# A change to a kernel

A Trainium2 kernel in raw Bass. Each change is traced through the code before it is run; then its result is given, and at the end why.

## The inputs

From the reference program:

~~~python
D_MODEL = 1024
BATCH = 1
SEQ = 256
DEPTH = 1
N_HEADS_ATTN = 8
HEAD_DIM = 64
ATTN_WIDTH = N_HEADS_ATTN * HEAD_DIM
MOBA_BLOCK = 256
MOBA_TOPK = 3
Q_CHUNK = 32
ROPE_THETA = 500000.0
ROT_DIM = HEAD_DIM // 4
CONV_WIDTH = 512
CONV_K = 3
N_BRANCH = 2
IN_COLS = 3 * ATTN_WIDTH + 3 * CONV_WIDTH + N_BRANCH * D_MODEL
N_GROUPS = 4
EXPERTS_PER_GROUP = 8
N_EXPERTS = N_GROUPS * EXPERTS_PER_GROUP
TOPK_IN_GROUP = 2
D_EXPERT = 512
MOE_BLOCK = 128
N_MOD = 6
EPS = 1e-6
PLE_DIM = 256
HG_HEADS = 4
HG_DK = 128
HG_DV = 128
HG_KW = HG_HEADS * HG_DK
HG_VW = HG_HEADS * HG_DV
HG_CHUNK = 64
FOX_HEADS = 8
FOX_DH = 64
FOX_W = FOX_HEADS * FOX_DH
FOX_BLOCK = 128
D_FF = ((-(-8 * D_MODEL // 3) + 255) // 256) * 256
OFF_HG_Q = 0
OFF_HG_F = OFF_HG_Q + HG_KW
OFF_HG_I = OFF_HG_F + HG_KW
OFF_HG_G = OFF_HG_I + HG_VW
OFF_FOX_Q = OFF_HG_G + HG_VW
OFF_FOX_K = OFF_FOX_Q + FOX_W
OFF_FOX_V = OFF_FOX_K + FOX_W
OFF_FOX_F = OFF_FOX_V + FOX_W
OFF_GATE = OFF_FOX_F + FOX_HEADS
def setup_inputs(seed=0):
    out = dict(first_inputs(seed))
    for name, value in second_inputs(seed + 1).items():
        if name != "x":
            out[name + "_2"] = value
    return out
def setup_inputs(seed=0):
    import zlib
    import numpy as np
    out = dict(_drawn_inputs(seed))
    spreads = {}
    factors = {'g_norm1': 4.88,
     'g_norm2': 12.185,
     'g_q': 38.724,
     'g_k': 33.949,
     'conv_b': 37.905,
     'b_rg': 200.0,
     'b_re': 64.0,
     'norm_mix_g_2': 5.412,
     'hg_lb_logits_2': 8.0,
     'hg_onorm_g_2': 31.927,
     'fox_q_norm_g_2': 168.137,
     'fox_k_norm_g_2': 184.277,
     'norm_ffn_g_2': 23.02,
     'norm_ple_g_2': 200.0,
     'p_2': 10.075,
     'w_ple_gate_2': 21.269,
     'w_ple_proj_2': 10.056,
     'fox_f_bias_2': 7.11}
    for name, (base, spread) in spreads.items():
        noise = np.random.default_rng([zlib.crc32(name.encode()), seed]).standard_normal(out[name].shape)
        drawn = base * np.exp(spread * noise) if base else spread * noise
        out[name] = __import__('jax').numpy.asarray(drawn.astype(out[name].dtype))
    for name, factor in factors.items():
        out[name] = (out[name] * factor).astype(out[name].dtype)
    return out
~~~

## The kernel

This version passes the check below. Parts that the changes do not touch are left out, as marked.

~~~python
from contextlib import ExitStack
import concourse.bass as bass
from concourse import mybir
import numpy as np
F32 = mybir.dt.float32
I32 = mybir.dt.int32
F32R = mybir.dt.float32r
ALU = mybir.AluOpType
ACT = mybir.ActivationFunctionType
AX = mybir.AxisListType
P = 128
D = 1024
KD = D // P
T = 256
TT = T // P
HEADS = 8
DH = 64
# ... lines 18 to 23 left out
EXPERTS = GROUPS * PER_GROUP
ROUTES = GROUPS + EXPERTS
PAIRS = EXPERTS // 2
# ... lines 27 to 32 left out
HG = 4
EPS = 1e-6
SCALE = DH ** -0.5
BIG = 1e30
COL = 512
SLOTS = 6
SLOT = KD * COL
LEVELS = [64, 32, 16, 8, 4, 2, 1]
SC = 3 * P
C_IDENT = 0
C_ONES = C_IDENT + P
# ... lines 44 to 46 left out
C_CAUSAL = C_SIN + TT * HALF
C_BEFORE = C_CAUSAL + SC
C_UPTO = C_BEFORE + P
C_LEVEL = C_UPTO + P
C_IOTA = C_LEVEL + len(LEVELS) * P
C_ALL = C_IOTA + CAP
# ... lines 53 to 60 left out
def constant_table():
# ... lines 62 to 65 left out
    causal = np.where(i[None, :] <= i[:, None], 0.0, -BIG)
# ... lines 67 to 76 left out
    for table, at in ((np.cos(angle), C_COS), (np.sin(angle), C_SIN)):
        c[:, at:at + TT * HALF] = table.reshape(TT, P, HALF).transpose(1, 0, 2).reshape(P, TT * HALF)
    return c
class Rotation:
    def __init__(self, psum, first, count, order, done, free, released, uncounted=()):
        self.psum, self.first, self.count, self.done, self.free = psum, first, count, done, free
        self.index = {name: n for n, name in enumerate(order)}
# ... lines 84 to 97 left out
    def claim(self, pe, name):
        assert self.index[name] == self.claimed, (name, self.order[self.claimed])
        self.claimed += 1
        if self.index[name] >= self.count:
            pe.wait_ge(*self.released[self.order[self.index[name] - self.count]])
        return self.bank(name)
    def ready(self, engine, name):
        engine.wait_ge(self.done, self.done_at[name])
        return self.bank(name)
# ... lines 107 to 109 left out
def two_blocks(nc, A, consts, out):
    with ExitStack() as ctx:
# ... lines 112 to 117 left out
        def sem(name):
            if name not in sems:
                sems[name] = ctx.enter_context(nc.semaphore(name))
            return sems[name]
        ps = ctx.enter_context(nc.psum_tensor("ps", [P, 8, 512], F32))
        ring = sb("ring", [P, SLOTS, SLOT])
        cst = sb("cst", [P, C_ALL])
# ... lines 125 to 135 left out
        sp = sb("sp", [P, 4, SC])
        pT = sb("pT", [P, 2, SC])
        acc = sb("acc", [P, 2, COL])
# ... lines 139 to 144 left out
        fz = sb("fz", [P, 4, TT * HEADS])
# ... lines 146 to 168 left out
        ident = cst[:, C_IDENT:C_IDENT + P]
        ones = cst[:, C_ONES:C_ONES + P]
        causal = cst[:, C_CAUSAL:C_CAUSAL + SC]
        before = cst[:, C_BEFORE:C_BEFORE + P]
        upto = cst[:, C_UPTO:C_UPTO + P]
# ... lines 174 to 176 left out
        SECOND = {"": 0, "_b": 1}
        def pc(name, at=0, n=None):
            a = PARAM_AT[name] + at
            return pcol[:, a:a + (dict(PARAM_ROWS)[name] if n is None else n)]
        def part(at, tiles):
            return arena[:, at * T:(at + tiles) * T]
# ... lines 183 to 187 left out
        qT = part(12, 4).rearrange("p (c t) -> p c t", t=T)
        kT = part(16, 4).rearrange("p (c t) -> p c t", t=T)
# ... lines 190 to 195 left out
        pT_flat = flat(pT[:, :, :], "p a b -> p (a b)")
# ... lines 197 to 206 left out
        S = part(0, 1).rearrange("p (t c) -> p t c", t=TT)
# ... lines 208 to 221 left out
        SCRATCH = 2
        khT = xbT
        bT = uT_flat[:, 0:HG * T].rearrange("p (h t) -> p h t", h=HG)
# ... lines 225 to 237 stand in the diff
        hsq = [ya_flat[:, n * P:(n + 1) * P] for n in range(HG * TT)]
        ACTP = 2 * T
        act_lead = [flat(twin["gates"][:, :, :], "p t c -> p (t c)")[:, m * ACTP:(m + 1) * ACTP] for m in range(8)]
        act_lead += [flat(twin["ya"][:, :, :, :], "p a c t -> p (a c t)")[:, m * ACTP:(m + 1) * ACTP] for m in range(3)]
        act_rest = [twin["arena"][:, m * ACTP:(m + 1) * ACTP] for m in range(11)]
# ... lines 243 to 254 left out
        UNITS2 = [f"{name}{u}" for name in ("fq", "hf", "hq", "fk", "fv", "hi", "hg") for u in range(2)]
# ... lines 256 to 258 left out
        dense_order += [f"wo{c}{t}" for c, t in WO] + [f"moe{n}" for n in range(4)]
        dense_order += UNITS2 + [f"pa_b{t}{h}" for t, h in TH] + [f"pb_b{t}{h}" for t, h in TH]
# ... lines 261 to 278 stand in the diff
        ADA_ORDER = [0, 1, 2, 3, 6, 7, 8, 9, 4, 5, 10, 11]
        ADA_PE = (0, 1, 2, 3, 4, 5, 10, 11)
# ... lines 281 to 283 left out
        for name in UNITS1:
# ... lines 285 to 290 left out
            if name in ADA_AT:
                small_order.append(f"ada{ADA_AT[name]}")
            if name in ARAW_AT:
                small_order.append(f"araw{ARAW_AT[name]}")
        small_order += ["ada10", "araw11", "ada11", "mt00", "mt01", "mt10", "mt11", "x1t00", "x1t01", "rb",
# ... lines 296 to 303 stand in the diff
        for name in UNITS2:
            if (name, "mid") in ATT2_AT:
                small_order += att2[ATT2_AT[name, "mid"]]
            if name == "fq0":
                small_order.append("fox")
            if name == "fq1":
                small_order.append("rsb")
            if name == "fk0":
# ... lines 312 to 322 stand in the diff
        small_order += ["mt_b00", "mt_b01", "mt_b10", "mt_b11"]
        small_order += [f"xf{t}{h}" for t, h in TH]
        small_order += [f"at{m}" for m in range(FFN_CHUNKS - 2)] + ["ppt", f"at{FFN_CHUNKS - 2}"]
        small_order += [f"pp{t}{h}" for t, h in TH] + [f"at{FFN_CHUNKS - 1}"] + [f"xp{t}{h}" for t, h in TH]
# ... lines 327 to 336 left out
        for tag in ("", "_b"):
            for n in range(4):
                for t in range(TT):
                    dense_released[f"gate{tag}{n}{t}"] = sem("gates_ready"), TT * n + t + 1 + 8 * SECOND[tag]
            for n, (t, h) in enumerate(TH):
                dense_released[f"pa{tag}{t}{h}"] = sem("pa_done"), n + 1 + 4 * SECOND[tag]
                dense_released[f"pb{tag}{t}{h}"] = sem("pb_done"), n + 1 + 4 * SECOND[tag]
# ... lines 344 to 353 left out
        for n, (t, h) in enumerate(TH):
# ... lines 355 to 357 left out
            for tag in ("", "_b"):
                small_released[f"mt{tag}{t}{h}"] = sem("merged_rest"), n + 1 + 4 * SECOND[tag]
            for i, name in enumerate(("xm", "xf", "xp")):
                small_released[f"{name}{t}{h}"] = sem("norm_rest"), TT * KD * i + 4 * n + 4
        for u in range(2):
            small_released[f"ho{u}"] = sem("ho_read"), u + 1
            small_released[f"yt{u}"] = sem("hy_rest"), u + 1
            for tag in ("", "_b"):
                small_released[f"tq{tag}{u}"] = sem("qT_ready"), u + 1 + 2 * SECOND[tag]
                small_released[f"tk{tag}{u}"] = sem("kT_ready"), u + 1 + 2 * SECOND[tag]
# ... lines 368 to 375 left out
                small_released[f"pt{tag}{h}"] = sem("pT_ready"), h + 1 + HEADS * SECOND[tag]
# ... lines 377 to 381 left out
        small = Rotation(ps, 4, 4, small_order, sem("small_done"), [sem(f"small_free{b}") for b in range(4)],
                         small_released)
# ... lines 384 to 387 left out
        def cols(w, at, n=COL):
            return w[:, at:at + n].rearrange("(k p) n -> p k n", p=P)
        def rows_of(w, at=0, n=None):
# ... lines 391 to 412 left out
        def weights(name, slot, loads, unit, size=SLOT):
# ... lines 414 to 466 left out
        DOWN = []
# ... lines 468 to 481 left out
        M = {name: m for m, name in enumerate(split_chunks)}
# ... lines 483 to 493 left out
        def lead_home(m):
# ... lines 495 to 500 left out
            at = 3 if m < 14 else 1
            return at, ring_r[:, at, :]
        def lead_holds(m):
            if m in IN_ARENA:
                return small_after(IN_ARENA[m])
            first = {0: small_after("araw2"), 1: small_after("araw1"), 14: (sem("moe_w3_used"), PAIRS),
# ... lines 507 to 527 left out
        def lead_w(m, at, n=COL):
            return lead_home(m)[1][:, at:at + n]
        def rest_w(m, at, n=COL):
# ... lines 531 to 538 left out
        def _(sp_):
# ... lines 540 to 544 left out
            sp_.dma_start(cst[:, 0:C_FIRST], consts[:, 0:C_FIRST]).then_inc(sem("first_in"), 16)
            load("ada0")
            sp_.dma_start(x[:, :, :], A["x"][0].rearrange("(t p) d -> p t d", p=P)).then_inc(sem("x_in"), 16)
            for name in loads1[1:]:
                load(name)
                if name == "k":
                    sp_.dma_start(cst[:, C_FIRST:], consts[:, C_FIRST:]).then_inc(sem("cst_in"), 16)
# ... lines 552 to 579 left out
        def _(pool):
            nc.gpsimd.memset(uT[:, :, 0:2], 0.0).then_inc(sem("pad_ready"), 1)
            pool.dma_start(br[:, 0:GROUPS], A["b_rg"].to_broadcast([P, GROUPS])).then_inc(sem("route_in"), 16)
            pool.dma_start(br[:, GROUPS:], A["b_re"].to_broadcast([P, EXPERTS])).then_inc(sem("route_in"), 16)
            pool.dma_start(wr[:, :, 0:GROUPS], A["w_rg"][0].rearrange("(k p) n -> p k n", p=P)).then_inc(sem("route_in"), 16)
            pool.dma_start(wr[:, :, GROUPS:], A["w_re"][0].rearrange("(k p) n -> p k n", p=P)).then_inc(sem("route_in"), 16)
            pool.dma_start(wfox[:, :, :], cols(w_in2, 3584, HEADS)).then_inc(sem("fox_in"), 16)
            pool.dma_start(fbias[:, :], A["fox_f_bias_2"].to_broadcast([P, HEADS])).then_inc(sem("fox_in"), 16)
            def rest_weights(m):
                if len(halves(m)) == 2:
                    w, rest, lead = halves(m)[1]
                    pool.wait_ge(sem("w_lead"), lead_done[m + 1])
                    for a in (0, HALF_SLOT // 2):
# ... lines 593 to 615 stand in the diff
                    small.ready(pool, "yt1")
                    pool.dma_start(prows, A["p_2"][0, 0].rearrange("(t p) n -> p t n", p=P)).then_inc(sem("p_in"), 16)
            for m in range(M["pproj"], len(split_chunks)):
                rest_weights(m)
        @block.tensor
        def _(pe):
            mm = nc.tensor.matmul
# ... lines 623 to 626 left out
            def weights_ready(m, at):
                if at < HALF_SLOT:
                    pe.wait_ge(sem("w_rest_a"), m + 1)
                else:
                    pe.wait_ge(sem("w_rest_b"), rest_pool[m] + 1 + (at >= HALF_SLOT + HALF_SLOT // 2))
# ... lines 632 to 642 left out
            def channel_tiles(name, chunk_name, u, h_ready):
                m = M[chunk_name]
                o = dense.claim(pe, name)
                for j in range(2):
                    at = (2 * u + j) * P
# ... lines 648 to 674 left out
            def modulation(c):
                o = small.claim(pe, f"ada{c}")
                if c in ADA_PE:
                    pe.wait_ge(sem("acc_act"), ADA_PE.index(c) + 1)
# ... lines 679 to 691 left out
            def head_transposes(name, row, ready, count):
                pe.wait_ge(sem(ready), count)
                for u in range(2):
                    o = small.claim(pe, f"{name}{u}")
                    for j in range(2):
                        for t in range(TT):
                            c = 2 * u + j
                            last = nc.tensor.transpose(o[:, j * T + t * P:j * T + (t + 1) * P],
                                                       row[:, t, c * P:(c + 1) * P], ident)
                    last.then_inc(small.done, 1)
            def scores(tag, h):
                o = small.claim(pe, f"qk{tag}{h}")
# ... lines 704 to 709 stand in the diff
            def probs_transposes(tag, h):
                o = small.claim(pe, f"pt{tag}{h}")
                pe.wait_ge(sem("probs_ready"), h + 1 + HEADS * SECOND[tag])
# ... lines 713 to 715 left out
            def weighted_values(tag, h):
                o = small.claim(pe, f"pv{tag}{h}")
                pe.wait_ge(sem("pT_ready"), h + 1 + HEADS * SECOND[tag])
                a = DH * (h % 2)
                p = pT[:, h % 2, :]
                mm(o[a:a + DH, 0:P], lhsT=vrow[:, 0, h * DH:(h + 1) * DH], rhs=p[:, 0:P], start=True, stop=True)
                for t in range(TT):
# ... lines 723 to 741 stand in the diff
                    else:
                        weighted_values(tag, h)
            def merged_transposes(tag, t):
                for h in range(2):
                    pe.wait_ge(sem("merged_ready"), 2 * t + h + 1 + 4 * SECOND[tag])
# ... lines 747 to 754 left out
            nc.tensor.transpose(o[:, 0:KD], prow[0:KD, :], ident[0:KD, 0:KD]).then_inc(small.done, 1)
            pe.wait_ge(sem("params_in"), 16 * (len(PARAM_ROWS) - 1))
            o = small.claim(pe, "params")
            nc.tensor.transpose(o[:, 0:PARAM_N], prow[0:PARAM_N, :], ident[0:PARAM_N, 0:PARAM_N]).then_inc(small.done, 1)
# ... lines 759 to 788 left out
            def out_rows(tag, c, t):
                m = M[f"wo{tag}{c}"]
                o = dense.claim(pe, f"wo{tag}{c}{t}")
                for k in range(KD):
                    pe.wait_ge(sem("merged_rest"), 2 * t + k // 4 + 1 + 4 * SECOND[tag])
# ... lines 794 to 868 left out
            def pair_of_experts(i, done, ahead, signal, base):
# ... lines 870 to 888 left out
                for half, Y in enumerate((HA, HB)):
# ... lines 890 to 894 left out
                    last.then_inc(sem(f"moe_ys{half}_done"), 1)
                pe.wait_ge(sem("moe_st_ready"), i + done + 1)
                for half in range(2):
                    pe.wait_ge(sem(f"moe_ys{half}_ready"), i + done + 1)
# ... lines 899 to 934 left out
            def level(name):
                n = level_names.index(name)
# ... lines 937 to 955 stand in the diff
                pe.wait_ge(*rows_ready("hi", 1))
                for t in range(TT):
                    o = small.claim(pe, f"ho{t}")
                    for h in range(HG):
                        into, v = o[:, h * P:(h + 1) * P], irow[:, :, h * P:(h + 1) * P]
# ... lines 961 to 969 left out
            for name in UNITS2:
# ... lines 971 to 973 left out
                else:
                    at = ATT2_AT.get((name, "mid"))
# ... lines 976 to 980 left out
                    token_factors()
                if name == "fk0":
# ... lines 983 to 993 stand in the diff
                if (name, "end") in ATT2_AT:
                    attention_step("_b", att2[ATT2_AT[name, "end"]])
# ... lines 996 to 998 left out
            pe.wait_ge(sem("values_rest"), 2 * HEADS)
# ... lines 1000 to 1045 left out
            def down_tile(f, t):
                c = f // 4
                m, first = M[f"down{c}"], DOWN[c][0]
                for h in range(2):
                    at = (f - first) * D + h * COL
# ... lines 1051 to 1076 left out
        def _(act_):
# ... lines 1078 to 1092 left out
                af(pT[:, h % 2, :], src[:, 0:SC], ACT.Copy).then_inc(sem("pT_ready"), 1)
# ... lines 1094 to 1125 left out
            def norm_leads(name, gain_name, units):
                for t, h in units:
                    src = small.ready(act_, f"{name}{t}{h}")
                    for j in range(4):
                        k = 4 * h + j
                        af(lead_h[:, k, t * P:(t + 1) * P], src[:, j * P:(j + 1) * P], ACT.Identity,
                           scale=pc(gain_name, k, 1)).then_inc(sem("norm_lead"), 1)
# ... lines 1133 to 1153 left out
            def modulation_out(c):
                src = small.ready(act_, f"ada{c}")
                if c in ADA_ROWS:
                    half = c % 2
                    into = (ga1b if c < 6 else ga2b)[:, half * COL:(half + 1) * COL]
# ... lines 1159 to 1176 left out
            for k in range(KD):
                af(lead_h[:, k, :], xnT[:, k, :], ACT.Identity, bias=mod[:, k:k + 1],
                   scale=scale1[:, k:k + 1]).then_inc(sem("h1_lead"), 1)
# ... lines 1180 to 1228 left out
            af(r1[:, 6, :], r1[:, 5, :], ACT.Exp).then_inc(sem("second_exp_ready"), 1)
            def experts(rounds, done, ahead):
                def tokens_out(count):
                    act_.wait_ge(sem("moe_gather0_done"), count)
                    for k in range(4):
                        af(xs[:, k, :], GA[:, k * P:(k + 1) * P], ACT.Identity, scale=scale2[:, k:k + 1],
                           bias=mod[:, 3 * KD + k:3 * KD + k + 1]).then_inc(sem("moe_xs0_ready"), 1)
# ... lines 1236 to 1258 left out
            def decay(n):
                act_.wait_ge(sem("diff_ready"), n + 1)
                af(E[n % 2], E[n % 2], ACT.Exp).then_inc(sem("decay_ready"), 1)
            for unit in UNITS2:
# ... lines 1263 to 1274 left out
                elif name == "hf":
                    if u == 0:
                        act_.wait_ge(sem("fox_abs_ready"), 1)
                        af(fz[:, 2, :], fz[:, 1, :], ACT.Exp, scale=-1.0).then_inc(sem("fox_exp_ready"), 1)
                        act_.wait_ge(sem("fox_exp_ready"), 1)
# ... lines 1280 to 1285 stand in the diff
                        af(QE[0], QE[0], ACT.Ln).then_inc(sem("logf_ready"), 1)
                    act_.wait_ge(sem("hq_scaled"), u + 1)
                    af(two_tiles(QE[1], u), two_tiles(qhT, u), ACT.Tanh, scale=0.5).then_inc(sem("hq_tanh"), 1)
                elif name == "hg":
                    src = dense.ready(act_, unit)
                    af(sg[:, u, :], src, ACT.Tanh, scale=rs[:, 3, u:u + 1]).then_inc(sem("hg_tanh"), 1)
                else:
                    n = int(name[-1])
                    src = dense.ready(act_, unit)
                    af(gates[:, u, n * COL:(n + 1) * COL], src, ACT.Tanh, scale=rs[:, 3, u:u + 1]).then_inc(sem("gates_ready"), 1)
                if unit == "fq1":
                    src = small.ready(act_, "rsb")
                    af(rsb, src[:, 0:T], ACT.Copy).then_inc(sem("rsb_ready"), 1)
# ... lines 1299 to 1318 stand in the diff
                        af(ya_l[:, :, t * P:(t + 1) * P], src.rearrange("p (c t) -> p c t", t=P), ACT.Identity,
                           scale=oghalf[:, 0:1]).then_inc(sem("hy_lead"), 1)
# ... lines 1321 to 1340 left out
            for m in range(FFN_CHUNKS):
                lead_weights(M["ffn0"] + m + 1)
                for t in range(TT):
# ... lines 1344 to 1347 left out
                    af(fsil[t], src[:, 0:T], ACT.Silu, scale=rs[:, 4, t:t + 1]).then_inc(sem("fsil_ready"), 1)
# ... lines 1349 to 1376 left out
        def _(dve):
            v = nc.vector
            chain = [0]
            def link(ins):
                chain[0] += 1
                ins.then_inc(sem("dve_chain"), 1)
                dve.wait_ge(sem("dve_chain"), chain[0])
            def mark(ins):
                chain[0] += 1
                ins.then_inc(sem("dve_chain"), 1)
            def settle():
                dve.wait_ge(sem("dve_chain"), chain[0])
            def release(ins, banks, name):
                ins.then_inc(*banks.freed(name))
                dve.wait_ge(*banks.released[name])
# ... lines 1392 to 1407 left out
            def head_norm(row, n, rope, signal):
# ... lines 1409 to 1423 left out
                t4 = [rtmp[:, i, :].rearrange("p (t h r) -> p t h r", t=TT, h=HEADS) for i in range(4)]
                for dst, a, b in ((0, x1, c4), (1, x2, s4), (2, x2, c4), (3, x1, s4)):
                    mark(v.tensor_tensor(t4[dst], a, b, ALU.mult))
# ... lines 1427 to 1444 stand in the diff
                    else:
                        release(ins, small, f"qk{tag}{h}")
                v.tensor_scalar(aneg[:, h, :], amax[:, h, :], -SCALE, None, ALU.mult).then_inc(sem("max_ready"), 1)
            def normalise(tag, h):
                dve.wait_ge(sem("exp_ready"), 2 * h + 2 + 2 * HEADS * SECOND[tag])
# ... lines 1450 to 1453 left out
            def values_rest(tag, h, y_lead, y_rest):
                src = small.ready(dve, f"pv{tag}{h}")
                dve.wait_ge(sem("values_lead"), h + 1 + HEADS * SECOND[tag])
                a = DH * (h % 2)
                v.tensor_tensor(y_rest[a:a + DH, h // 2, :], src[a:a + DH, 0:T],
                                y_lead[a:a + DH, h // 2, :].bitcast(F32), ALU.subtract).then_inc(sem("values_rest"), 1)
# ... lines 1460 to 1463 left out
            def rest_weights(m):
                w, rest, lead = halves(m)[0]
                dve.wait_ge(sem("w_lead"), lead_done[m] + 1)
                v.tensor_tensor(rest, w, lead.bitcast(F32), ALU.subtract).then_inc(sem("w_rest_a"), 1)
            def gated_a(tag, t, h):
                src = dense.ready(dve, f"pa{tag}{t}{h}")
                dve.wait_ge(sem("gates_ready"), TT * h + t + 1 + 8 * SECOND[tag])
                g = gates[:, t, h * COL:(h + 1) * COL]
                v.scalar_tensor_tensor(g, g, 1.0, src, ALU.add, ALU.mult).then_inc(sem("pa_done"), 1)
            def gated_b(tag, t, h):
                src = dense.ready(dve, f"pb{tag}{t}{h}")
                n = 2 * t + h + 1 + 4 * SECOND[tag]
                dve.wait_ge(sem("gates_ready"), TT * (2 + h) + t + 1 + 8 * SECOND[tag])
                g = gates[:, t, D + h * COL:D + (h + 1) * COL]
                into = merged[:, t, h * COL:(h + 1) * COL]
# ... lines 1479 to 1481 left out
                v.tensor_tensor(into, into, g, ALU.add).then_inc(sem("merged_ready"), 1)
            def merged_rests(tag, t):
                for h in range(2):
                    src = small.ready(dve, f"mt{tag}{t}{h}")
                    dve.wait_ge(sem("merged_lead"), 2 * t + h + 1 + 4 * SECOND[tag])
# ... lines 1487 to 1518 left out
            def modulation(c):
                slot = arrived(dve, f"ada{c}")
                small.ready(dve, f"ada{ADA_ORDER[acc_n[c] - 2]}")
                into, w = ada_acc(c), wide(slot)
# ... lines 1523 to 1561 left out
            for n in range(HEADS + 4):
# ... lines 1563 to 1568 left out
                    u = n - 4
                    src = dense.ready(dve, f"bg{u}")
                    v.tensor_tensor(two_tiles(ybT, u), pair(src), two_tiles(xbT, u), ALU.mult).then_inc(sem("yb_ready"), 1)
# ... lines 1572 to 1578 stand in the diff
                    conv(2 * (n - 2))
                    conv(2 * (n - 2) + 1)
                if n in (7, 8):
# ... lines 1582 to 1611 left out
            for n, (c, t) in enumerate(WO):
# ... lines 1613 to 1617 left out
                into = x[:, t, c * COL:(c + 1) * COL]
                v.tensor_tensor(into, into, wo_tmp, ALU.add).then_inc(sem("x1_ready"), 1)
# ... lines 1620 to 1630 left out
            index = cst[:, C_IOTA:C_IOTA + EXPERTS].unsqueeze(1)
# ... lines 1632 to 1686 left out
            def experts(first_round, rounds, done, ahead):
# ... lines 1688 to 1697 left out
                with dve.Fori(0, PAIRS * rounds) as i:
# ... lines 1699 to 1706 left out
                    for half, Y in enumerate((HA, HB)):
                        dve.wait_ge(sem(f"moe_ys{half}_done"), i + done + 1)
                        v.tensor_tensor(ys[:, half * COL:(half + 1) * COL], Y, ga2b[:, half * COL:(half + 1) * COL],
                                        ALU.mult).then_inc(sem(f"moe_ys{half}_ready"), 1)
# ... lines 1711 to 1733 left out
            v.scalar_tensor_tensor(fz[:, 1, :], fz[:, 3, :], -1.0, fz[:, 3, :], ALU.mult, ALU.max).then_inc(sem("fox_abs_ready"), 1)
            link(v.tensor_scalar(fz[:, 0, :], fz[:, 3, :], 0.0, None, ALU.min))
            dve.wait_ge(*rows_ready("fq", 1))
# ... lines 1737 to 1743 left out
            rest_weights(M["hq"])
            hf_scaled(1)
# ... lines 1746 to 1755 stand in the diff
            v.tensor_scalar(khT, fg, -0.5, 0.5, ALU.mult, ALU.add).then_inc(sem("fg_ready"), 1)
            rest_weights(M["fk"])
            dve.wait_ge(sem("logf_ready"), 1)
# ... lines 1759 to 1769 left out
            for u in range(2):
                dve.wait_ge(sem("hq_tanh"), u + 1)
                link(v.scalar_tensor_tensor(two_tiles(qhT, u), two_tiles(QE[1], u), 1.0, two_tiles(qhT, u), ALU.add, ALU.mult))
# ... lines 1773 to 1779 stand in the diff
                    mark(v.tensor_tensor(d[:, :, 0:P], b[:, :, P - 1:P].to_broadcast([P, HG, P]), b[:, :, 0:P],
                                    ALU.subtract))
                    last = v.tensor_copy(d[:, :, P:T], b[:, :, P:T])
                else:
                    m = int(name[3:])
                    b, d = (z.rearrange("p h (n two m) -> p (h n) two m", two=2, m=m) for z in (bT, E[n % 2]))
                    mid = b[:, :, 0, m - 1:m].to_broadcast([P, HG * T // (2 * m), m])
                    mark(v.tensor_tensor(d[:, :, 0, :], mid, b[:, :, 0, :], ALU.subtract))
# ... lines 1788 to 1809 stand in the diff
                release(v.scalar_tensor_tensor(sg[:, u, :], sg[:, u, :], 1.0, src, ALU.add, ALU.mult), dense, f"hg{u}")
            dve.wait_ge(sem("scores_zeroed"), 1)
            n_levels = len(level_names)
            for step in range(n_levels + 1):
# ... lines 1814 to 1825 stand in the diff
                    gate_out(step - 8)
            scores_out(n_levels - 1)
            def hgrn_rows():
                for t in range(TT):
                    src = small.ready(dve, f"ho{t}")
                    dve.wait_ge(sem("hsq_ready"), HG * (t + 1))
# ... lines 1832 to 1843 left out
            def hgrn_rests():
                for t in range(TT):
                    src = small.ready(dve, f"yt{t}")
                    dve.wait_ge(sem("hy_lead"), t + 1)
                    v.scalar_tensor_tensor(ya_r[:, :, t * P:(t + 1) * P], src.rearrange("p (c t) -> p c t", t=P), oghalf[:, 0:1],
# ... lines 1849 to 1863 stand in the diff
            rest_weights(M["pb_b"])
            for t, h in TH:
                gated_a("_b", t, h)
# ... lines 1867 to 1875 stand in the diff
                src = dense.ready(dve, f"wo_b{c}{t}")
                into = x[:, t, c * COL:(c + 1) * COL]
                v.scalar_tensor_tensor(into, src, 0.5, into, ALU.mult, ALU.add).then_inc(sem("x3_ready"), 1)
# ... lines 1879 to 1907 left out
            for n, (t, h) in enumerate(TH):
                src = dense.ready(dve, f"down{t}{h}")
                into = x[:, t, h * COL:(h + 1) * COL]
                v.tensor_tensor(into, into, src, ALU.add).then_inc(sem("x4_ready"), 1)
# ... lines 1912 to 1916 left out
            for n, (c, t) in enumerate(WO):
                dve.wait_ge(sem("ple_tanh"), n + 1)
                into = x[:, t, c * COL:(c + 1) * COL]
                link(v.scalar_tensor_tensor(th[n % 2], th[n % 2], 1.0, pph[:, t, c * COL:(c + 1) * COL], ALU.add, ALU.mult))
                v.tensor_tensor(into, into, th[n % 2], ALU.add).then_inc(sem("out_ready"), 1)
# ... lines 1922 to 1940 left out
~~~

## The check

Each version is built for the chip and then run in the instruction-level simulator with its race detector on. The run must end, and the outputs must be finite and agree with the reference within bounds. A version can fail by a data race, a semaphore race, a deadlock, NaN or inf, wrong values, a read of memory that it has not written, or a refusal by the build. The simulator fills memory that was never written with NaN and refuses most reads of bytes that still belong to an earlier tile.

## Change 1, to the kernel above

~~~diff
--- before.py
+++ after.py
@@ -225,13 +225,14 @@
         qhT = ring[:, SCRATCH, 0:4 * T].rearrange("p (h t) -> p h t", h=HG)
         irow = ring[:, SCRATCH, 4 * T:8 * T].rearrange("p (t c) -> p t c", t=TT)
         yrow = ring[:, SCRATCH, 8 * T:12 * T].rearrange("p (t c) -> p t c", t=TT)
-        fmask = ring[:, SCRATCH, 12 * T:12 * T + SC]
         rsb = ring[:, SCRATCH, 14 * T:15 * T]
         ya_flat = flat(ya[:, :, :, :], "p a c t -> p (a c t)")
         E = [ya[:, n, :, :] for n in range(2)]
         G16 = gates_flat.rearrange("p (n t) -> p n t", t=T)
         QE = [G16[:, 4 * n:4 * n + 4, :] for n in range(2)]
-        KE = [G16[:, 8 + 4 * n:12 + 4 * n, :] for n in range(2)]
+        KE = [part(0, 4).rearrange("p (h t) -> p h t", t=T),
+              ring[:, SCRATCH, 8 * T:12 * T].rearrange("p (h t) -> p h t", t=T)]
+        QL = [ring[:, SCRATCH, (12 + 2 * n) * T:(14 + 2 * n) * T] for n in range(2)]
         sg = ga2b[:, :].rearrange("p (t c) -> p t c", t=TT)
         scT = flat(ybT[:, :, :], "p c t -> p (c t)").rearrange("p (n t) -> p n t", t=P)
         scX = pT_flat[:, 0:HG * P].rearrange("p (h t) -> p h t", t=P)
@@ -261,18 +262,18 @@
         dense_order += [f"wo_b{c}{t}" for c, t in WO]
         dense_order += [f"ffn{m}{t}" for m in range(FFN_CHUNKS) for t in range(TT)]
         dense_order += [f"down{t}{h}" for t, h in TH] + [f"ple{c}{t}" for c, t in WO]
-        def attention_names(n, tag, bias):
+        def attention_names(n, tag):
             names = []
             if n < HEADS:
-                names += [f"bias{n}"] * bias + [f"qk{tag}{n}"]
+                names.append(f"qk{tag}{n}")
             if 0 <= n - 2 < HEADS:
                 names.append(f"pt{tag}{n - 2}")
             if 0 <= n - 3 < HEADS:
                 names.append(f"pv{tag}{n - 3}")
             return names
         ATT_STEPS = HEADS + 3
-        att1 = [attention_names(n, "", False) for n in range(ATT_STEPS)]
-        att2 = [attention_names(n, "_b", True) for n in range(ATT_STEPS)]
+        att1 = [attention_names(n, "") for n in range(ATT_STEPS)]
+        att2 = [attention_names(n, "_b") for n in range(ATT_STEPS)]
         ATT1_AT = {unit: n for n, unit in enumerate(UNITS1[UNITS1.index("xb1"):][:ATT_STEPS])}
         ADA_AT = {"v0": 6, "cg0": 7, "bg1": 8, "gate01": 9, "gate20": 4, "gate30": 5}
         ARAW_AT = {"gate11": 4, "gate21": 5, "gate31": 10}
@@ -296,8 +297,8 @@
                         "x1t10", "lgt0", "x1t11", "lgt1", "rank"]
         n_block1 = len(small_order)
         level_names = ["cross"] + [f"lev{m}" for m in LEVELS] + ["diag"]
-        level_units = {n: ["cross"] if n == "cross" else [n + "a", n + "b"] for n in level_names}
-        LEVEL_AT = {unit: n for n, unit in enumerate(UNITS2[UNITS2.index("fk1"):][:len(level_names)])}
+        level_units = {n: [n] if n != "diag" else ["diaga", "diagb"] for n in level_names}
+        LEVEL_AT = {unit: n for n, unit in enumerate(UNITS2[UNITS2.index("fv0"):][:len(level_names)])}
         places = [(unit, half) for unit in UNITS2[UNITS2.index("gate_b10"):] for half in ("mid", "end")]
         ATT2_AT = {place: n for n, place in enumerate(places[:ATT_STEPS])}
         small_order += [f"xm{t}{h}" for t, h in TH]
@@ -312,11 +313,11 @@
                 small_order += ["tq_b0", "tq_b1"]
             if name in LEVEL_AT:
                 small_order += level_units[level_names[LEVEL_AT[name]]]
-            if name == "hi0":
+            if name == "hg0":
                 small_order += ["tk_b0", "tk_b1"]
-            if name == "gate_b10":
+            if name == "gate_b11":
                 small_order += ["ho0", "ho1"]
-            if name == "gate_b20":
+            if name == "gate_b21":
                 small_order += ["yt0", "yt1"]
             if (name, "end") in ATT2_AT:
                 small_order += att2[ATT2_AT[name, "end"]]
@@ -593,23 +594,11 @@
                         b = a + HALF_SLOT // 2
                         nc.gpsimd.tensor_tensor(rest[:, a:b], w[:, a:b], lead[:, a:b].bitcast(F32),
                                                 ALU.subtract).then_inc(sem("w_rest_b"), 1)
-            def decayed_keys(n):
-                pool.wait_ge(sem("decay_ready"), n + 1)
-                if n >= 2:
-                    small.ready(pool, level_units[level_names[n - 2]][-1])
-                nc.gpsimd.tensor_tensor(KE[n % 2], khT, E[n % 2], ALU.mult).then_inc(sem("ke_ready"), 1)
             for m in range(M["fq"]):
                 rest_weights(m)
             dense.ready(pool, "pb11")
             nc.gpsimd.memset(scT, 0.0).then_inc(sem("scores_zeroed"), 1)
-            for m in range(M["fq"], M["fv"] + 1):
-                rest_weights(m)
-            decayed_keys(0)
-            for n in range(1, len(level_names) - 1):
-                decayed_keys(n)
-                if n % 2 == 1:
-                    rest_weights(M["fv"] + (n + 1) // 2)
-            for m in range(M["gate_b2"], M["pproj"]):
+            for m in range(M["fq"], M["pproj"]):
                 rest_weights(m)
                 if m == M["pb_b"]:
                     dense.ready(pool, "gate_b31")
@@ -704,6 +693,16 @@
                 pe.wait_ge(sem("qT_ready"), h // 4 + 1 + 2 * SECOND[tag])
                 pe.wait_ge(sem("kT_ready"), h // 4 + 1 + 2 * SECOND[tag])
                 a = DH * (h % 2)
+                if SECOND[tag]:
+                    pe.wait_ge(sem("fox_c_ready"), 1)
+                    first, second = (fz[:, 0, t * HEADS + h:t * HEADS + h + 1].to_broadcast([P, P]) for t in range(TT))
+                    for n, (t, s) in enumerate(((0, 0), (1, 0), (1, 1))):
+                        into = o[:, n * P:(n + 1) * P]
+                        mm(into, lhsT=qT[a:a + DH, h // 2, t * P:(t + 1) * P], rhs=kT[a:a + DH, h // 2, s * P:(s + 1) * P],
+                           start=True, stop=False)
+                        mm(into, lhsT=first, rhs=ones if s else upto, start=False, stop=s == 0)
+                    mm(o[:, 2 * P:SC], lhsT=second, rhs=upto, start=False, stop=True).then_inc(small.done, 1)
+                    return
                 mm(o[:, 0:P], lhsT=qT[a:a + DH, h // 2, 0:P], rhs=kT[a:a + DH, h // 2, 0:P], start=True, stop=True)
                 mm(o[:, P:SC], lhsT=qT[a:a + DH, h // 2, P:T], rhs=kT[a:a + DH, h // 2, :], start=True,
                    stop=True).then_inc(small.done, 1)
@@ -723,19 +722,10 @@
                     last = mm(o[a:a + DH, P:T], lhsT=vrow[:, t, h * DH:(h + 1) * DH], rhs=p[:, (1 + t) * P:(2 + t) * P],
                               start=t == 0, stop=t == 1)
                 last.then_inc(small.done, 1)
-            def key_bias(h):
-                o = small.claim(pe, f"bias{h}")
-                pe.wait_ge(sem("fox_c_ready"), 1)
-                first, second = (fz[:, 0, t * HEADS + h:t * HEADS + h + 1].to_broadcast([P, P]) for t in range(TT))
-                mm(o[:, 0:P], lhsT=first, rhs=upto, start=True, stop=True)
-                mm(o[:, P:T], lhsT=first, rhs=ones, start=True, stop=False)
-                mm(o[:, P:T], lhsT=second, rhs=upto, start=False, stop=True).then_inc(small.done, 1)
             def attention_step(tag, names):
                 for name in names:
                     h = int(name[-1])
-                    if name.startswith("bias"):
-                        key_bias(h)
-                    elif name.startswith("qk"):
+                    if name.startswith("qk"):
                         scores(tag, h)
                     elif name.startswith("pt"):
                         probs_transposes(tag, h)
@@ -937,19 +927,28 @@
                 if name != "diag":
                     pe.wait_ge(sem("qe_ready"), n + 1)
                     pe.wait_ge(sem("ke_ready"), n + 1)
-                q, k = (qhT, khT) if name == "diag" else (QE[n % 2], KE[n % 2])
                 if name == "cross":
                     o = small.claim(pe, "cross")
                     for h in range(HG):
-                        last = mm(o[:, h * P:(h + 1) * P], lhsT=k[:, h, 0:P], rhs=q[:, h, P:T], start=True, stop=True)
+                        last = mm(o[:, h * P:(h + 1) * P], lhsT=KE[n % 2][:, h, 0:P], rhs=QL[n % 2][:, h * P:(h + 1) * P],
+                                  start=True, stop=True)
+                    last.then_inc(small.done, 1)
+                    return
+                if name != "diag":
+                    o = small.claim(pe, name)
+                    for j in range(HG * TT):
+                        h, t = j // TT, j % TT
+                        half = slice(j * P // 2, (j + 1) * P // 2)
+                        last = mm(o[:, half], lhsT=KE[n % 2][:, h, t * P:(t + 1) * P], rhs=QL[n % 2][:, half], start=True,
+                                  stop=True)
                     last.then_inc(small.done, 1)
                     return
                 for u, unit in enumerate(level_units[name]):
                     o = small.claim(pe, unit)
                     for j in range(4):
                         h, t = (4 * u + j) // TT, j % TT
-                        last = mm(o[:, j * P:(j + 1) * P], lhsT=k[:, h, t * P:(t + 1) * P],
-                                  rhs=q[:, h, t * P:(t + 1) * P], start=True, stop=True)
+                        last = mm(o[:, j * P:(j + 1) * P], lhsT=khT[:, h, t * P:(t + 1) * P],
+                                  rhs=qhT[:, h, t * P:(t + 1) * P], start=True, stop=True)
                     last.then_inc(small.done, 1)
             def hgrn_values():
                 pe.wait_ge(*small.released["diagb"])
@@ -983,11 +982,11 @@
                     head_transposes("tq_b", qrow, "q_normed", 2)
                 if name in LEVEL_AT:
                     level(level_names[LEVEL_AT[name]])
-                if name == "hi0":
+                if name == "hg0":
                     head_transposes("tk_b", krow, "k_normed", 2)
-                if name == "gate_b10":
+                if name == "gate_b11":
                     hgrn_values()
-                if name == "gate_b20":
+                if name == "gate_b21":
                     for t in range(TT):
                         pe.wait_ge(sem("y_rows"), t + 1)
                         transposes(f"yt{t}", yrow[:, t, :], 0)
@@ -1280,6 +1279,11 @@
                         af(fz[:, 2, :], fz[:, 2, :], ACT.Ln, bias=1.0).then_inc(sem("fox_ln_ready"), 1)
                     act_.wait_ge(sem("hf_scaled"), u + 1)
                     af(two_tiles(khT, u), two_tiles(khT, u), ACT.Exp, scale=-1.0).then_inc(sem("hf_exp"), 1)
+                    if u == 1:
+                        act_.wait_ge(sem("hf_exp"), 2)
+                        af(khT, khT, ACT.Ln, bias=1.0).then_inc(sem("hf_ln"), 1)
+                        act_.wait_ge(sem("hf_ln"), 1)
+                        af(QE[0], khT, ACT.Exp, scale=-1.0).then_inc(sem("sigmoid_ready"), 1)
                 elif name == "hq":
                     if u == 0:
                         act_.wait_ge(sem("fg_ready"), 1)
@@ -1299,20 +1303,21 @@
                 if unit == "fk0":
                     for i in range(2):
                         copy_out(two_tiles(qT, i), small, f"tq_b{i}", "qT_ready")
+                if unit == "fk1":
                     decay(0)
                 if unit in LEVEL_AT and LEVEL_AT[unit] + 1 < len(level_names) - 1:
                     decay(LEVEL_AT[unit] + 1)
-                if unit == "hi0":
+                if unit == "hg0":
                     for i in range(2):
                         copy_out(two_tiles(kT, i), small, f"tk_b{i}", "kT_ready")
-                if unit == "gate_b10":
+                if unit == "gate_b11":
                     for t in range(TT):
                         src = small.ready(act_, f"ho{t}")
                         for h in range(HG):
                             c = t * HG + h
                             af(hsq[c], src[:, h * P:(h + 1) * P], ACT.Square,
                                accum_out=hms[:, c:c + 1]).then_inc(sem("hsq_ready"), 1)
-                if unit == "gate_b20":
+                if unit == "gate_b21":
                     for t in range(TT):
                         src = small.ready(act_, f"yt{t}")
                         act_.wait_ge(sem("hsq_ready"), TT * HG)
@@ -1427,18 +1432,12 @@
                 settle()
                 link(v.tensor_tensor(x1, t4[0], t4[1], ALU.subtract))
                 v.tensor_tensor(x2, t4[2], t4[3], ALU.add).then_inc(sem(signal), 1)
-            def score_max(tag, h, bias):
+            def score_max(tag, h):
                 if h >= 4:
                     small.ready(dve, f"pt{tag}{h - 4}")
-                mask = causal
-                if bias:
-                    b = small.ready(dve, f"bias{h}")
-                    mask = fmask
-                    link(v.tensor_tensor(mask[:, 0:P], causal[:, 0:P], b[:, 0:P], ALU.add))
-                    release(v.tensor_tensor(mask[:, P:SC], causal[:, P:SC], b[:, 0:T], ALU.add), small, f"bias{h}")
                 src = small.ready(dve, f"qk{tag}{h}")
                 for t, (a, b) in enumerate(((0, P), (P, SC))):
-                    ins = v.tensor_tensor_reduce(out=sp[:, h % 4, a:b], in0=src[:, a:b], in1=mask[:, a:b], scale=1.0,
+                    ins = v.tensor_tensor_reduce(out=sp[:, h % 4, a:b], in0=src[:, a:b], in1=causal[:, a:b], scale=1.0,
                                                  scalar=-3e38, op0=ALU.add, op1=ALU.max, accum_out=amax[:, h, t:t + 1])
                     if t == 0:
                         link(ins)
@@ -1572,7 +1571,7 @@
                 if n >= 4:
                     values_rest("", n - 4, ya_l, ya_r)
                 if n < HEADS:
-                    score_max("", n, False)
+                    score_max("", n)
                 if 1 <= n <= HEADS:
                     normalise("", n - 1)
                 if n in (2, 3):
@@ -1746,10 +1745,8 @@
             dve.wait_ge(sem("fox_ln_ready"), 1)
             link(v.tensor_tensor(fz[:, 0, :], fz[:, 0, :], fz[:, 2, :], ALU.subtract))
             v.tensor_scalar(fz[:, 0, :], fz[:, 0, :], -1.0 / SCALE, None, ALU.mult).then_inc(sem("fox_c_ready"), 1)
-            dve.wait_ge(sem("hf_exp"), 2)
+            dve.wait_ge(sem("sigmoid_ready"), 1)
             fg = QE[0]
-            link(v.tensor_scalar(khT, khT, 1.0, None, ALU.add))
-            link(v.reciprocal(fg, khT))
             for h in range(HG):
                 mark(v.tensor_scalar(fg[:, h, :], fg[:, h, :], lbt[:, 4, h:h + 1], lbt[:, 7, h:h + 1], ALU.mult, ALU.add))
             settle()
@@ -1773,7 +1770,6 @@
             def differences(n):
                 name = level_names[n]
                 if n >= 2:
-                    dve.wait_ge(sem("ke_ready"), n - 1)
                     dve.wait_ge(sem("qe_ready"), n - 1)
                 if name == "cross":
                     b, d = bT, E[n % 2]
@@ -1788,22 +1784,46 @@
                     last = v.tensor_tensor(d[:, :, 1, :], b[:, :, 1, :], mid, ALU.subtract)
                 settle()
                 last.then_inc(sem("diff_ready"), 1)
-            def decayed_queries(n):
+            def decayed(n):
+                name = level_names[n]
                 dve.wait_ge(sem("decay_ready"), n + 1)
                 if n >= 2:
-                    small.ready(dve, level_units[level_names[n - 2]][-1])
-                v.tensor_tensor(QE[n % 2], qhT, E[n % 2], ALU.mult).then_inc(sem("qe_ready"), 1)
+                    small.ready(dve, level_names[n - 2])
+                if name == "cross":
+                    k, key, d, q, query, e = (z[:, :, at:at + P] for z, at in ((KE[n % 2], 0), (khT, 0), (E[n % 2], 0), (qhT, P),
+                                                                               (qhT, P), (E[n % 2], P)))
+                    q = QL[n % 2].rearrange("p (h t) -> p h t", t=P)
+                else:
+                    m = int(name[3:])
+                    k, key, d, query, e = (z.rearrange("p h (n two m) -> p (h n) two m", two=2, m=m)[:, :, half, :]
+                                           for z, half in ((KE[n % 2], 0), (khT, 0), (E[n % 2], 0), (qhT, 1), (E[n % 2], 1)))
+                    q = QL[n % 2].rearrange("p (n m) -> p n m", m=m)
+                v.tensor_tensor(k, key, d, ALU.mult).then_inc(sem("ke_ready"), 1)
+                v.tensor_tensor(q, query, e, ALU.mult).then_inc(sem("qe_ready"), 1)
             def scores_out(n):
                 name = level_names[n]
                 if name == "cross":
                     src = small.ready(dve, "cross")
                     release(v.tensor_copy(scX.rearrange("p h t -> p (h t)"), src), small, "cross")
-                    return
-                at = C_IDENT if name == "diag" else C_LEVEL + (n - 1) * P
-                mask = cst[:, at:at + P].bitcast(I32).unsqueeze(1).to_broadcast([P, 4, P])
-                for u, unit in enumerate(level_units[name]):
-                    src = small.ready(dve, unit)
-                    release(v.copy_predicated(scT[:, 4 * u:4 * u + 4, :], mask, src.rearrange("p (n t) -> p n t", t=P)), small, unit)
+                elif name == "diag":
+                    mask = ident.bitcast(I32).unsqueeze(1).to_broadcast([P, 4, P])
+                    for u, unit in enumerate(level_units[name]):
+                        src = small.ready(dve, unit)
+                        release(v.copy_predicated(scT[:, 4 * u:4 * u + 4, :], mask, src.rearrange("p (n t) -> p n t", t=P)),
+                                small, unit)
+                else:
+                    m = int(name[3:])
+                    at = C_LEVEL + (n - 1) * P
+                    src = small.ready(dve, name)
+                    for t in range(TT):
+                        into = scT[:, t * HG:(t + 1) * HG, :].rearrange("p n (b two m) -> p n b two m", two=2, m=m)[:, :, :, 1, :]
+                        mask = cst[:, at:at + P].bitcast(I32).rearrange("p (b two m) -> p b two m", two=2, m=m)[:, :, 1, :]
+                        part_ = src[:, t * T:(t + 1) * T].rearrange("p (n b m) -> p n b m", n=HG, m=m)
+                        ins = v.copy_predicated(into, mask.unsqueeze(1).to_broadcast([P, HG, P // (2 * m), m]), part_)
+                        if t == 0:
+                            mark(ins)
+                        else:
+                            release(ins, small, name)
             def gate_out(u):
                 src = dense.ready(dve, f"hg{u}")
                 dve.wait_ge(sem("hg_tanh"), u + 1)
@@ -1814,12 +1834,12 @@
                 if step < n_levels - 1:
                     differences(step)
                 if 1 <= step < n_levels:
-                    decayed_queries(step - 1)
+                    decayed(step - 1)
                 if step >= 2:
                     scores_out(step - 2)
-                if step in (2, 4, 6, 8):
-                    rest_weights(M["fv"] + step // 2)
-                if step == 3:
+                if step in (1, 3, 5, 7):
+                    rest_weights(M["hi"] + step // 2)
+                if step == 4:
                     dve.wait_ge(*rows_ready("fk", 1))
                     head_norm(krow, 3, False, "k_normed")
                 if step >= 8:
@@ -1849,15 +1869,15 @@
                                            ya_l[:, :, t * P:(t + 1) * P].bitcast(F32), ALU.mult,
                                            ALU.subtract).then_inc(sem("hy_rest"), 1)
             for n in range(HEADS + 4):
-                if n == 5:
+                if n == 7:
                     hgrn_rests()
                 if n >= 4:
                     values_rest("_b", n - 4, yb_l, yb_r)
                 if n < HEADS:
-                    score_max("_b", n, True)
+                    score_max("_b", n)
                 if 1 <= n <= HEADS:
                     normalise("_b", n - 1)
-                if n == 1:
+                if n == 2:
                     hgrn_rows()
                 if n in (1, 5, 9):
                     rest_weights(M["gate_b2"] + (n - 1) // 4)
@@ -1867,9 +1887,9 @@
             rest_weights(M["wo_b0"])
             for t, h in TH[0:3]:
                 gated_b("_b", t, h)
-            rest_weights(M["wo_b1"])
             merged_rests("_b", 0)
             gated_b("_b", 1, 1)
+            rest_weights(M["wo_b1"])
             merged_rests("_b", 1)
             rest_weights(M["ffn0"])
             for n, (c, t) in enumerate(WO):
~~~

### Trace

1. Hunks in order.
 - Views: `fmask` goes. `KE[0]` becomes `part(0, 4)`, `KE[1]` ring slot 2 at 8T:12T (`yrow`'s bytes), `QL` 12T:14T and 14T:16T (over `rsb`).
 - Names: `bias{n}` goes, and each level is one bank except diag.
 - Places: levels start at fv0, tk_b moves to hg0, ho to gate_b11, yt to gate_b21.
 - Pool loses `decayed_keys`.
 - PE: bias folded into `scores`, half-width level matmuls.
 - ACT: sigmoid by Ln and Exp, `decay(0)` at fk1.
 - DVE: `score_max` without bias, `decayed`, `scores_out`, shifted `rest_weights`, `hgrn_rows` at n=2, `hgrn_rests` at n=7, `wo_b1` later.

2. Does `QL` fit and clash? SLOT is 8*512 = 4096 = 16T, so `QL[1]` ends at the slot's end. Its first half is `rsb`. The first write is `decayed(1)` on DVE, after the `hq_tanh` waits. ACT gives `hq_tanh` only after `hq_scaled`, so the printed scaling is over. `KE[1]` shares with `yrow`, which `hgrn_rows` writes only after ho, and ho follows every level on PE. These close. Some of the other users of `part(0, 4)` in block 2 are on lines left out.

3. Are the packed queries indexed alike? For m=64, `query` has shape [p, 8, 64]; for m=1, [p, 512, 1]. Each (h,t) pair takes 64 columns, j = 2h+t, and PE uses `slice(j*P//2, (j+1)*P//2)`: 0:64, then 256:320 for j=4, last 448:512. `scores_out` takes 256 columns for four j and writes `scT` rows 0..3, then 4..7. Old row 4u+j is the same index. The output is 512 fp32, one bank.

4. Key columns in the second half of each block are not written for a level, so PE multiplies stale data there. An output row belongs to one key, and the predicated copy takes only rows the level mask names, so stale rows are dropped. Slot 2 held earlier weights; whether all of `part(0, 4)` was written is on left-out lines.

5. Reuse in `decayed`: for n=2, `small.ready(dve, "cross")` shows that PE has finished with `KE[0]` and `QL[0]`; for n=7 it waits for lev2 (n=5 is lev4, so the name used is `level_names[5]`, lev4). `E[n%2]` is rewritten after `qe_ready` n-1, and both readers are now earlier DVE instructions. The lost `ke_ready` wait guarded Pool, which no longer reads.

6. The `scores` bias: region 0 is started, added to and finished before region 1 starts, and likewise region 2. The Trainium skill's PSUM page says a first matmul clears bits over the whole bank, not data; completed regions survive. Key block 0 gets first·upto, block 1 first·ones + second·upto, as before. `fox_c_ready` is waited for.

7. Sigmoid: ACT waits `hf_exp` 2, then `hf_ln` 1, and computes exp(-ln(1+e)) = 1/(1+e). `QE[0]` is in `gates`, whose block 1 reads by DVE come before `hf_scaled`. DVE waits `sigmoid_ready` before touching `khT`. Closed.

8. Could the new order deadlock? Levels: fv0 cross, hi0 lev32, hg0 lev8 then tk, gate_b01 lev1, gate_b10 diag. lev8 takes cross's bank (released at step 2); tk0 takes lev64's; qk_b0 takes tk_b1's, freed by ACT at hg0. gate_b10's dense bank is hg0's, released at step 8, which needs only lev2. `head_norm` at step 4 precedes `decayed(4)`. rest hi, hg, gate_b0, gate_b1 at steps 1, 3, 5, 7 move with the units. No cycle in the printed lines.

9. The later part: order is qk0, diaga, diagb, qk1, qk2, pt0, ho0, ho1, qk3, pt1, pv0. ho0 takes diagb's bank, ho1 qk1's; pv0 needs ho0, read at n=2. At n=7, yt0 takes pv2's bank (released n=6) and yt1 takes qk6's (n=6). No cycle.

10. The same order raises another question: who uses `pT`? `scX = pT_flat[:, 0:HG * P]`, columns 0:512, holds the cross scores that `scores_out(0)` stores for the later value product. ACT writes `pT[:, h % 2, :]`: pt_b0 covers 0:384, pt_b1 covers 384:768. Before the change ho was at gate_b10, after only qk_b0 in "mid"; pt_b0 came at gate_b11 "mid", later on PE than ho. A ready pt_b0 then implied finished ho reads.

11. Now gate_b11 "mid" is `att2[2]` = qk_b2, pt_b0, and PE calls `hgrn_values()` after it. pt_b0's completion no longer covers ho. `hgrn_values` waits for `diagb`'s release and the hi rows; neither holds ACT. The printed copy is `af(pT[:, h % 2, :], src[:, 0:SC], ACT.Copy)`, and `pT_ready` orders only pv.

12. Could ACT's own order close it? The hsq block at gate_b11 waits for ho0 and ho1; a pt_b0 copy issued after that block would be ordered. Where ACT runs its "mid" step, any extra guard at the copy, and the PE lines reading `scX` are left out. If the step follows PE's order, the copy comes first and overwrites 384 of the 512 cross-score columns while PE may read them.

13. Weighing: packing, banks, the bias sum and the sigmoid close. The remaining exposure is ACT's pt_b0 copy against ho's read of `scX`, an order the moved hunk removed without a printed replacement. The forecast is an unordered write and read of `pT`, with considerable doubt because ACT's step position is unseen.

Verdict before the run: it fails with a data race (chance of passing: 45 in 100).

### Result

The version failed with a data race.

~~~text
RaceCondition: Single-core race (core 0)
WRITE(pT) without proper synchronization with prior op READ(pT) which is PE instruction #3014, but this WRITE is only synchronized with PE instructions through #2997.
Prior Instruction I-3693 :  PE Matmult wait:S[small_free3]>=6 out=[dt.float32@ps_set+3584:[[4096, 128], [1, 128]]] in=[dt.float32@ring_set+9216:[[24576, 128], [1, 128]], dt.float32@pT_set:[[768, 128], [1, 128]]] start_tensor_calc=True stop_tensor_calc=False tile_size=(128, 128) tile_position=(0, 0) 
Current Instruction I-6434 : ACT Activation wait:S[small_done]>=90 out=[dt.float32@pT_set:[[768, 128], [1, 384]]] in=[dt.float32@ps_set+2560:[[4096, 128], [1, 384]], 0, 1, 0] func=ActivationFunctionType.Copy  update:S[pT_ready]++1
~~~

## Trying a fix

Steps 10 to 13 found it: ACT #I-6434, the 384-column `pT` copy waiting only for `small_done` 90, is covered through PE #2997, while `ho1`'s cross product is PE #3014. The copy must wait for `ho1`; guarding the `pt_b0` copy also orders `pt_b1`'s later ACT write.

~~~diff
--- before.py
+++ after.py
@@ -1090,4 +1090,6 @@
             def probs_out(tag, h):
                 src = small.ready(act_, f"pt{tag}{h}")
+                if tag and h == 0:
+                    small.ready(act_, "ho1")
                 af(pT[:, h % 2, :], src[:, 0:SC], ACT.Copy).then_inc(sem("pT_ready"), 1)
             def values_out(tag, h, y_lead):
~~~

The wait covers both `ho` products, so `scX` is read before ACT replaces it. `ho1` needs `qk_b1`'s bank, which `score_max` frees before DVE needs further probabilities; `pt_b1` and `pv_b0` follow `ho1` on PE, so no cycle shows. The name `tag` in the left-out function header is likely but unseen, and a hidden second race over `part(0, 4)` or slot 2 remains possible. Passing is favoured. Chance of passing: 72 in 100.

The patched version passed the check.

The pass bears out the cause: ACT's pt_b0 copy now waits for `ho1`, so the patch cures the fault, though it was not run on a chip. It gives up overlapping that copy, and the ACT work behind it, with the ho products. Using `tag` was a guess at a left-out header, borne out by the build. Placing ho before `att2[2]` at gate_b11, in `small_order` and on PE, is another place to mend, untried.

## Why change 1 failed

A write must wait for the other engine's last read of the same bytes. The rule comes from the message and the Trainium skill's overview. In the passing kernel ho stood at gate_b10, before pt_b0 on PE, so pt_b0's completion count implied that those reads were done.

A chip could be harmed: the skill calls unsynchronised access by parallel engines a real hazard, and the copy can overwrite scores still to be read.

The trace in hindsight. The forecast was right, by the true cause. Steps 10 and 11 decided it: the shared `pT` bytes and the moved ho reads.

Step 10: "after only qk_b0" is false; the old `att2[0]` also put bias0 before ho. Step 8: "needs only lev2" is false; at step 8 `decayed(7)` runs first and waits `decay_ready` 8. Step 5: "for n=7 it waits for lev2" is false, as its own bracket corrects: `level_names[5]` is lev4. Step 11: "`pT_ready` orders only pv" is false; `small_released[f"pt{tag}{h}"]` also makes it the release of pt's small bank, though neither use puts the ho reads before the copy.

Step 12 rested on left-out ACT lines for the copy's place, which the message settled. Steps 2 and 4 also left lines unseen, on `part(0, 4)`; the patched version's pass shows no fault there in the simulator.

To carry over. When a change moves one engine's reads of an aliased buffer past another instruction whose completion count released that buffer's next writer, check that the writer's wait still covers the last read.
